# A change to a kernel

A Trainium2 kernel in raw Bass. Each change is traced through the code before it is run; then its result is given, and at the end why.

## The inputs

From the reference program:

~~~python
D_MODEL = 2048
BATCH = 1
SEQ = 256
DEPTH = 1
MIX_WIDTH = D_MODEL
ATTN_WIDTH = MIX_WIDTH // 2
SSM_WIDTH = MIX_WIDTH - ATTN_WIDTH
ATTN_HEAD_DIM = 128
ATTN_HEADS = ATTN_WIDTH // ATTN_HEAD_DIM
MOBA_BLOCK = 256
MOBA_TOPK = 3
Q_CHUNK = 32
SSM_HEAD_DIM = 64
SSM_HEADS = SSM_WIDTH // SSM_HEAD_DIM
SSM_GROUPS = 2
SSM_HEADS_PER_GROUP = SSM_HEADS // SSM_GROUPS
SSM_STATE = 128
SSM_CONV = 4
SSD_CHUNK = 128
XBC_WIDTH = SSM_WIDTH + 2 * SSM_GROUPS * SSM_STATE
IN_COLS = 3 * ATTN_WIDTH + SSM_WIDTH + XBC_WIDTH + SSM_HEADS
SPLIT_POINTS = (ATTN_WIDTH, 2 * ATTN_WIDTH, 3 * ATTN_WIDTH,
                3 * ATTN_WIDTH + SSM_WIDTH, 3 * ATTN_WIDTH + SSM_WIDTH + XBC_WIDTH)
D_FF = 5632
FFN_CONV = 3
EPS = 1e-6
N_META = 16
CONV_W = D_MODEL // 2
N_CONV_GROUPS = 16
CONV_K = 3
RWKV_W = D_MODEL // 2
HEAD_N = 64
N_RWKV_HEADS = RWKV_W // HEAD_N
DECAY_LORA = 96
AAA_LORA = 96
GATE_LORA = 256
FFN_K = 3
RMS_EPS = 1e-6
GN_EPS = 64e-5
DECAY_SCALE = math.exp(-0.5)
def setup_inputs(seed=0):
    out = dict(first_inputs(seed))
    for name, value in second_inputs(seed + 1).items():
        if name != "x":
            out[name + "_2"] = value
    return out
def setup_inputs(seed=0):
    import zlib
    import numpy as np
    out = dict(_drawn_inputs(seed))
    spreads = {}
    factors = {'q_norm_w': 8.0,
     'k_norm_w': 8.0,
     'ssm_norm_w': 3.129,
     'norm2_w': 3.046,
     'ffn_conv_b': 3.011,
     'w_decay_up_2': 126.365,
     'a_up_2': 4.12,
     'a0_2': 3.118,
     'k_k_2': 200.0,
     'k_a_2': 8.184,
     'ln_x_w_2': 200.0,
     'ln_x_b_2': 200.0,
     'meta_tokens_2': 3.142,
     'g_pre_mix_2': 4.021,
     'r_k_2': 7.415,
     'g_post_mix_2': 7.663,
     'g_pre_ffn_2': 5.379,
     'g_post_ffn_2': 7.916,
     'w0_2': 8.0}
    for name, (base, spread) in spreads.items():
        noise = np.random.default_rng([zlib.crc32(name.encode()), seed]).standard_normal(out[name].shape)
        drawn = base * np.exp(spread * noise) if base else spread * noise
        out[name] = __import__('jax').numpy.asarray(drawn.astype(out[name].dtype))
    for name, factor in factors.items():
        out[name] = (out[name] * factor).astype(out[name].dtype)
    return out
~~~

## The kernel

This version passes the check below. Parts that the changes do not touch are left out, as marked.

~~~python
import math
from contextlib import ExitStack
import concourse.bass as bass
from concourse import mybir
ALU = mybir.AluOpType
ACT = mybir.ActivationFunctionType
F32 = mybir.dt.float32
F32R = mybir.dt.float32r
AX_X = mybir.AxisListType.X
P = 128
BIG = 1.0e30
class Semaphores:
    def __init__(self, nc):
        self.nc, self.made = nc, {}
    def __getitem__(self, name):
        if name not in self.made:
            self.made[name] = self.nc.alloc_semaphore(name)
        return self.made[name]
class Tally:
    def __init__(self, sem, names, start=0):
        self.sem, self.names, self.start = sem, names.split(), start
    def at(self, name, again=0):
        return self.sem, again * len(self.names) + (self.start + self.names.index(name) + 1)
# ... lines 24 to 37 left out
):
    _, SEQ, D = x.shape
# ... lines 40 to 50 left out
    RK = 4
# ... lines 52 to 54 left out
    RB = 96
    RC = 32
# ... lines 57 to 66 left out
    stream.phase("out2", 16, 32)
    stream.phase("ffn2", 4 * FCH + 8 * FCH, 24 * FCH)
# ... lines 69 to 86 stand in the diff
        before = HI_NORMS.index(name) if what in ("hi", "lo") else int(name[1])
        return S["norm_" + what], NORM_SIGNALS[what] * before + n
# ... lines 89 to 96 left out
    ident = sb("ident", [P, P])
# ... lines 98 to 104 left out
        at = sum(r[1] for r in rows)
# ... lines 106 to 153 left out
    M = {}
# ... lines 155 to 180 left out
    both = ExitStack()
    M.update(shared([
        ("z", [5, RW, RT], F32),
        ("bonus", [RW, RT], F32), ("low", [4, RT], F32), ("wc", [RW, 9], F32),
    ], both))
# ... lines 186 to 197 stand in the diff
        ("gate_b", [2, T2], F32), ("gate_c", [2, T2], F32),
    ]))
    M.update(shared([("t8", [RW, RT], F32), ("g_up", [2, 1024], F32), ("mixed", [KD, T2], F32)]))
# ... lines 201 to 209 stand in the diff
    def heads(kind, q):
        return Z[:, kind, 2 * q:2 * q + 2]
    def scratch(q):
        return M["low"][:, 0:2] if q else M["bonus"][:, 2:4]
    def over(ap, axis, n):
        wide = ap.unsqueeze(axis)
# ... lines 216 to 223 stand in the diff
    w_in2, w_out2, w_up2, w_dn2 = (unit_rows(w) for w in (w_in_2, w_out_2, w_gate_up_2, w_down_2))
    FIRST_IN2 = ("low", "g", "k0", "r0", "v0")
# ... lines 226 to 248 stand in the diff
        return next(s for s, (a, b) in enumerate(LOOP_ROWS) if b >= 4 * n + 4)
    HI_SLOT = {n: unit_end(n - 4) + 1 for n in range(4, 4 * len(LOOP_IN2) + 4)}
    LO_SLOT = {n: unit_end(n - 4) + 2 for n in range(4, 4 * len(LOOP_IN2) + 4)}
    n_param_loads = {"first_params": 0, "params_landed": 0}
    with nc.Block() as block:
        @block.sync
        def _(sp):
            def load(u, slot, src, wide=256):
                if not isinstance(u, int) or u >= NSLOT:
                    sp.wait_ge(S["lo_done"], u - NSLOT + 1)
                dst = raw[:, slot].rearrange("p (r n) -> p r n", r=RK)[:, :, 0:wide]
                sp.dma_start(dst, src).then_inc(landed[slot], 16)
            def load_group(u, w, c0, wide=256):
                for j in range(4):
                    load(u + j, j, w[j][:, :, bass.ds(c0, wide)], wide)
# ... lines 264 to 327 left out
            for n in range(8):
                g, tt = divmod(n, 2)
# ... lines 330 to 335 left out
        def _(pool):
            def select(out, in_, pattern, op, fill, base, mult):
                pool.wait_ge(S["made"], made[0])
                pool.affine_select(out=out, in_=in_, pattern=pattern, compare_op=op, fill=fill,
                                   base=base, channel_multiplier=mult).then_inc(S["made"], 1)
                made[0] += 1
            made = [0]
            for t, v in ((ones, 1.0), (ident, 1.0), (halves, 1.0)):
                pool.memset(t[:], v).then_inc(S["made"], 1)
# ... lines 345 to 349 left out
            def add_squares(name, sq, T, j):
                pool.wait_ge(*norm_at(name, "sq", j + 1))
                if j > 1:
                    pool.wait_ge(*norm_at(name, "add", j - 1))
                pool.tensor_tensor(sq[:, 0:4, 0:T], sq[:, 0:4, 0:T], sq[:, 4:8, 0:T], ALU.add) \
                    .then_inc(S["norm_add"], 1)
            def fold_squares(name, sq, T):
                pool.wait_ge(*norm_at(name, "add", 3))
                pool.tensor_tensor(sq[:, 0:2, 0:T], sq[:, 0:2, 0:T], sq[:, 2:4, 0:T], ALU.add) \
                    .then_inc(S["norm_add"], 1)
                pool.wait_ge(*norm_at(name, "add", 4))
# ... lines 361 to 366 left out
            def add_post(before, tc, squares):
                for k in range(KD):
                    pool.wait_ge(S["post_scaled"], before + k + 1)
                    pool.tensor_tensor(resid[:, k, tc], resid[:, k, tc], M["mixed"][:, k, tc],
                                       ALU.add).then_inc(S["post"], 1)
# ... lines 372 to 374 left out
            pool.memset(M["causal"][:], 0.0).then_inc(S["made"], 1)
# ... lines 376 to 389 left out
            pool.memset(M["upto"][:], 1.0).then_inc(S["made"], 1)
# ... lines 391 to 396 left out
            pool.memset(M["scan_keep"][:], 1.0).then_inc(S["made"], 1)
            made[0] += 1
            select(sk, sk, [[0, RT // RC], [1, RC]], ALU.is_gt, 0.0, 0, 0)
            for n in ("m_ldt", "m_lot", "m_r", "m_a", "m_ld"):
                pool.memset(M[n][0:RB], 1.0).then_inc(S["made"], 1)
            made[0] += 5
# ... lines 403 to 409 left out
            same("m_ldt", 16)
            beyond("m_ldt", ALU.is_gt, 1)
            same("m_r", RC)
            beyond("m_r", ALU.is_ge, 1)
            same("m_a", RC)
# ... lines 415 to 424 stand in the diff
                pool.tensor_tensor(heads(Z_B, q), heads(Z_B, q), M["kk_cur"][:], ALU.mult) \
                    .then_inc(S["b_made"], 1)
# ... lines 427 to 429 left out
                pool.tensor_tensor(heads(Z_B, q), heads(Z_B, q), heads(Z_K, q), ALU.mult) \
# ... lines 431 to 436 left out
        def _(act):
            def hi(u, slot):
# ... lines 439 to 442 left out
                act.activation(w_hi[:, slot], raw[:, slot], ACT.Copy).then_inc(S["hi_done"], 1)
# ... lines 444 to 451 left out
            def square(name, src, sq, j, tc):
                if j >= 2:
                    act.wait_ge(*norm_at(name, "add", j - 1))
# ... lines 455 to 512 left out
            act.activation(act_hi[:, 0:8, TC1], proj[:, 0:8], ACT.Copy).then_inc(S["mix_hi"], 1)
# ... lines 514 to 566 left out
            for g in range(2):
                act.wait_ge(S["yn_done"], 4 * g + 4)
                act.activation(act_hi[:, 8 + 4 * g:12 + 4 * g, TC1],
                               proj[:, 32 + 4 * g:36 + 4 * g], ACT.Copy).then_inc(S["mix_hi"], 1)
# ... lines 571 to 581 left out
            def ffn(name, norm, lead, cc, cb, vals, last_step):
# ... lines 583 to 597 left out
                def product_hi(i, u_down, dst):
# ... lines 599 to 601 left out
                    act.activation(dst[:], M["ff"][:], ACT.Copy).then_inc(S["ff_ffhi"], 1)
# ... lines 603 to 682 left out
            def side_act():
                for q in range(1, 4):
                    e = GROUP_END[LOOP_IN2.index(f"k{q}")]
# ... lines 686 to 692 left out
            def serve():
                for n, s in HI_SLOT.items():
                    if s == now[0]:
                        hi(uc + n, n % 4)
                next(side, None)
# ... lines 698 to 703 stand in the diff
                               psum[0:RB, 6, 0:256].rearrange("p (h k) -> p h k", k=64),
                               ACT.Copy).then_inc(S["rw_scalar"], 1)
                act.activation(M["b_tok"][0:RB], psum[0:RB, 6, 256:512], ACT.Copy) \
                    .then_inc(S["rw_scalar"], 1)
# ... lines 708 to 734 stand in the diff
                if s >= N_SLOT:
                    hi(uc + n, n % 4)
# ... lines 737 to 742 left out
            act.activation(act_hi[:, 0:8], y_conv, ACT.Copy).then_inc(S["mix_hi"], 1)
# ... lines 744 to 746 left out
            act.activation(t8[:], Z[:, Z_A], ACT.Square).then_inc(S["gn_sq"], 1)
# ... lines 748 to 757 left out
            act.activation(act_hi[:, 8:16], Z[:, Z_A, :, PAD:RT], ACT.Copy).then_inc(S["mix_hi"], 1)
# ... lines 759 to 767 left out
            act.wait_ge(*norm_at("n3", "add", 5))
# ... lines 769 to 777 left out
        def _(dve):
            def lo(u, slot):
                dve.wait_ge(S["hi_done"], u + 1)
                dve.tensor_tensor(w_lo[:, slot], raw[:, slot], w_hi[:, slot].bitcast(F32),
                                  ALU.subtract).then_inc(S["lo_done"], 1)
# ... lines 783 to 787 left out
            def leave(u_end, pair, dst, T, rows_=P, how="scaled", single=False):
                dve.wait_ge(S["unit_used"], u_end)
                src = bank_pair(pair, T, rows_)
                if single:
                    src = psum[0:rows_, 2 * pair, 0:T]
                if how == "scaled":
                    r = rstd[0:rows_, 0:T] if single else over(rstd[0:rows_, 0:T], 1, 2)
                    ins = dve.tensor_tensor(dst, src, r, ALU.mult)
                elif how == "added":
                    ins = dve.tensor_tensor(dst, src, dst, ALU.add)
# ... lines 798 to 800 left out
            def rstd_of(name, T, width, eps):
                dve.wait_ge(*norm_at(name, "ss", 1))
                dve.tensor_scalar(rstd[:, 0:T], psum[:, 7, 0:T], 1.0 / width, eps, ALU.mult,
                                  ALU.add).then_inc(S["norm_ms"], 1)
# ... lines 805 to 818 left out
            def link(ins):
                links[0] += 1
                ins.then_inc(S["dve_links"], 1)
                dve.wait_ge(S["dve_links"], links[0])
# ... lines 823 to 826 left out
            dve.tensor_copy(M["packs"][0:8, 0].rearrange("p (b e) -> p b e", b=2),
                            over(head_par[0:8, 4:6], 2, 64)).then_inc(S["d_placed"], 1)
            for n in range(8):
                tt, g = divmod(n, 4)
# ... lines 831 to 876 left out
            dve.wait_ge(S["made"], MADE_CAUSAL)
# ... lines 878 to 916 left out
            dve.tensor_tensor(act_lo[:, 0:8, TC1], proj[:, 0:8], act_hi[:, 0:8, TC1].bitcast(F32),
                              ALU.subtract).then_inc(S["mix_lo"], 1)
# ... lines 919 to 934 left out
            for i in range(6):
                if i == 1:
# ... lines 937 to 941 left out
                    for c in range(2):
                        cs = slice(c * CH, c * CH + CH)
                        dve.tensor_tensor_scan(s_[5][:, cs], ones[0:16, 0:CH], s_[4][:, cs], 0.0,
                                               ALU.mult, ALU.add).then_inc(S["dt_cum"], 1)
# ... lines 946 to 949 left out
                for k in range(1, 4):
                    for n in (2 * i, 2 * i + 1):
# ... lines 952 to 956 left out
                        dve.scalar_tensor_tensor(
                            out=cv, in0=proj[:, 32 + n, 0:T1 - k],
                            scalar=col(c_sconv + 12 * (3 - k) + n), in1=cv, op0=ALU.mult,
                            op1=ALU.add).then_inc(S["sc_taps"], 1)
# ... lines 961 to 974 left out
            for n in range(4):
                c, half = divmod(n, 2)
                dve.wait_ge(S["xs_turned"], n + 1)
                bank = (7, 4, 5, 6)[n]
                xt = psum[:, bank].rearrange("p (h k) -> p h k", k=64)
                hs = slice(8 * half, 8 * half + 8)
                dst = M["xdt"][:, c, 512 * half:512 * half + 512]
# ... lines 982 to 984 left out
                if c == 0:
                    dst = M["xdte"][:, 512 * half:512 * half + 512]
# ... lines 987 to 1062 left out
            for g in range(2):
                dve.wait_ge(S["mix_hi"], 2 + g)
                dve.tensor_tensor(act_lo[:, 8 + 4 * g:12 + 4 * g, TC1],
                                  proj[:, 32 + 4 * g:36 + 4 * g],
                                  act_hi[:, 8 + 4 * g:12 + 4 * g, TC1].bitcast(F32),
                                  ALU.subtract).then_inc(S["mix_lo"], 1)
# ... lines 1069 to 1074 left out
            def ffn(name, norm, lead, cc, vals, acc, last_step):
# ... lines 1076 to 1078 left out
                T = T1 + lead
# ... lines 1080 to 1163 left out
            dve.memset(Z[:, :, :, 0:PAD], 0.0).then_inc(S["pads"], 1)
# ... lines 1165 to 1198 left out
            def k_finish(q):
# ... lines 1200 to 1206 left out
                for j in range(2):
                    dve.tensor_scalar(tmp[:, j], heads(Z_B, q)[:, j], -1.0, col(c_ka + 2 * q + j),
                                      ALU.add, ALU.mult).then_inc(S["ka_made"], 1)
# ... lines 1210 to 1237 left out
                    link(dve.tensor_copy(M["wc"][:], Z[:, Z_R].rearrange(
                        "p a (c t) -> p a c t", t=RC)[:, :, :, RC - 1]))
                dve.tensor_tensor(heads(Z_R, q), heads(Z_R, q), rc[:], ALU.mult) \
                    .then_inc(S["q_ready"], 1)
            def v_shift(q):
# ... lines 1243 to 1248 left out
                for j in range(2):
                    dve.scalar_tensor_tensor(
                        out=t[:, j, PAD:RT], in0=tmp[:, j, 0:T2], scalar=col(c_mu + 16 + 2 * q + j),
                        in1=t[:, j, PAD:RT], op0=ALU.mult, op1=ALU.add).then_inc(S["v_made"], 1)
# ... lines 1253 to 1275 left out
            dve.wait_ge(S["made"], MADE_SCAN)
            for n in range(4):
                lo(u + 16 + n, n)
                for t in (2 * n, 2 * n + 1):
                    dve.wait_ge(S["low_out"], t + 1)
                    did(dve.tensor_tensor_scan(Z[:, Z_R, t], M["scan_keep"][:], Z[:, Z_K, t], 0.0,
                                               ALU.mult, ALU.add))
            after_own()
            dve.tensor_tensor(Z[:, Z_A], Z[:, Z_R], Z[:, Z_K], ALU.subtract) \
# ... lines 1285 to 1288 left out
            dve.wait_ge(S["evicted"], g0 + 4)
            at_once(r_finish(0))
# ... lines 1291 to 1306 stand in the diff
            gate_b, gate_c = M["gate_b"], M["gate_c"]
            now = [0]
            def leave_loop(n):
                kind, q = LOOP_IN2[n][0], int(LOOP_IN2[n][1])
                v = uc + 4 * n + 4
                if kind == "k":
                    leave(v, 0, kc[:, :, PAD:RT], T2)
                elif kind == "r":
                    leave(v, 0, rc[:, :, PAD:RT], T2)
                elif kind == "v":
                    leave(v, 0, heads(Z_V, q)[:, :, PAD:RT], T2)
                elif kind == "b":
# ... lines 1319 to 1321 left out
                elif kind == "c":
# ... lines 1323 to 1328 left out
            def conv_taps(q):
                y = y_conv[:, 2 * q:2 * q + 2]
                for k in range(3):
                    for p in range(2):
# ... lines 1333 to 1338 left out
                        dve.scalar_tensor_tensor(out=yp[:, k:T2], in0=gate_c[:, p, 0:T2 - k],
                                                 scalar=c, in1=yp[:, k:T2], op0=ALU.mult,
                                                 op1=ALU.add).then_inc(S["cv_step"], 1)
# ... lines 1342 to 1344 left out
            def side_dve():
                yield from v_shift(0)
                yield
                for n, name in enumerate(LOOP_IN2):
                    kind, q, e = name[0], int(name[1]), GROUP_END[n]
# ... lines 1350 to 1368 left out
                    elif kind == "h":
# ... lines 1370 to 1372 left out
            def serve():
                if now[0] in GROUP_END:
                    leave_loop(GROUP_END.index(now[0]))
                next(side, None)
                for n, s in LO_SLOT.items():
                    if s == now[0]:
                        lo(uc + n, n % 4)
                now[0] += 1
            for it in range(12):
                q, tt = divmod(it, 3)
                if tt == 0:
# ... lines 1384 to 1423 stand in the diff
                dve.wait_ge(*rw_pe.at("zm", it))
                dve.tensor_copy(zz[0:RB].rearrange("p h k -> p (h k)"),
                                psum[0:RB, 5, 0:512]).then_inc(S["rw_vector"], 1)
# ... lines 1427 to 1459 stand in the diff
            at_once(side)
            for n, s in LO_SLOT.items():
# ... lines 1462 to 1464 left out
            rk_a = Z[:, Z_A]
            u, g0 = stream.unit0["out2"], stream.group0["out2"]
            dve.wait_ge(S["mix_hi"], 4)
            dve.tensor_tensor(act_lo[:, 0:8], y_conv, act_hi[:, 0:8].bitcast(F32),
                              ALU.subtract).then_inc(S["mix_lo"], 1)
            dve.wait_ge(S["rw_end"], 12)
            for j in range(8):
                dve.wait_ge(S["gn_mean"], j + 1)
                ya = rk_a[:, j, PAD:RT]
                dve.scalar_tensor_tensor(out=ya, in0=psum[:, 4 + j % 4, 0:T2], scalar=-1.0 / 64,
                                         in1=ya, op0=ALU.mult, op1=ALU.add) \
# ... lines 1476 to 1483 left out
            for j in range(8):
                dve.wait_ge(S["gn_ss"], j + 1)
                dve.tensor_scalar(t8[:, j], psum[:, 4 + j % 4, 0:RT], 1.0 / 64, GN_EPS, ALU.mult,
                                  ALU.add).then_inc(S["gn_used"], 1)
# ... lines 1488 to 1506 left out
            dve.tensor_tensor(act_lo[:, 8:16], rk_a[:, :, PAD:RT], act_hi[:, 8:16].bitcast(F32),
                              ALU.subtract).then_inc(S["mix_lo"], 1)
# ... lines 1509 to 1540 left out
            for n in range(8):
                g, tt = divmod(n, 2)
# ... lines 1543 to 1546 left out
        def _(pe):
# ... lines 1548 to 1587 left out
            def sum_over(name, T):
                pe.wait_ge(*norm_at(name, "add", 5))
                pe.matmul(psum[:, 7, 0:T], ones[:], ss_part[:, 0:T], start=True, stop=True) \
                    .then_inc(S["norm_ss"], 1)
            pe.wait_ge(S["made"], MADE_CONSTS)
            pe.wait_ge(S["x_landed"], 48)
            for n in range(8):
                tt, g = divmod(n, 4)
# ... lines 1596 to 1703 left out
            for n in range(4):
                c, half = divmod(n, 2)
                bank = (7, 4, 5, 6)[n]
# ... lines 1707 to 1823 left out
                    kk_sums(0)
                unit(u + 16 + j, j, g0 % 2, act_hi, act_lo, 4 * j, T2, j == 0, j == 3)
# ... lines 1826 to 1836 stand in the diff
                bonus_sums(0)
                for q in range(1, 4):
                    while now[0] < GROUP_END[LOOP_IN2.index(f"k{q}")] + 5:
                        yield
                    kk_sums(q)
                    while now[0] < GROUP_END[LOOP_IN2.index(f"r{q}")] + 8:
# ... lines 1843 to 1845 left out
            def fill():
                next(side, None)
                for k in range(*LOOP_ROWS[now[0]]):
                    n, j, r = k // 16, k % 16 // RK, k % RK
                    if j == 0 and r == 0:
                        pe.wait_ge(S["evicted"], gc + n)
                    if r == 0:
                        pe.wait_ge(S["lo_done"], uc + 4 * n + j + 1)
                    mm = unit_row(j, 0, act_hi, act_lo, 4 * j, T2, j == 0, j == 3, r)
                    if r == RK - 1:
                        mm.then_inc(S["unit_used"], 1)
# ... lines 1857 to 1883 stand in the diff
                    pe.wait_ge(S["v_made"], 2 * q + 2)
                for kinds, bank in (((Z_A, Z_B), 6), ((Z_K, Z_V), 7)):
                    for a, kind in enumerate(kinds):
                        for p in range(2):
                            at = P * (2 * a + p)
                            mm = pe.transpose(psum[0:RB, bank, at:at + P],
# ... lines 1890 to 1980 stand in the diff
            t8 = M["t8"]
# ... lines 1982 to 2013 left out
            for n in range(8):
                g, tt = divmod(n, 2)
# ... lines 2016 to 2031 left out
def kernel(**inputs):
# ... lines 2033 to 2037 left out
    for name in _INS:
        a = np.ascontiguousarray(inputs[name])
        arrays[f"in_{name}"] = a
        args.append(nc.dram_tensor(f"in_{name}", a.shape, mybir.dt.from_np(a.dtype),
                                   kind="ExternalInput").ap())
# ... lines 2043 to 2047 left out
~~~

## The check

Each version is built for the chip and then run in the instruction-level simulator with its race detector on. The run must end, and the outputs must be finite and agree with the reference within bounds. A version can fail by a data race, a semaphore race, a deadlock, NaN or inf, wrong values, a read of memory that it has not written, or a refusal by the build. The simulator fills memory that was never written with NaN and refuses most reads of bytes that still belong to an earlier tile. The race detector takes semaphore waits and drains, with what follows from them, as order. Queue order serves between TensorE's matmuls and transposes, except in the row-tile case below; on another engine it does not order a compute instruction's write after an earlier compute instruction's read, whatever the distance. It also counts as data races, when nothing orders them, two engines on one PSUM bank and 32-partition quadrant, reads included; two matmuls from different row tiles of one tiling mode into one bank and quadrant; and two Pool instructions in which different Q7 cores both read or both write the same 16 partitions, the cores being counted from each operand's start partition. A wait on an engine's compute instruction covers its earlier compute instructions. Most reads of SBUF or PSUM bytes last written under another tensor's name are refused, padding included.

## Change 1, to the kernel above

~~~diff
--- before.py
+++ after.py
@@ -69,18 +69,17 @@
     chunks_before = {"ffn1": 0, "ffn2": FCH}
     S = Semaphores(nc)
     landed = [S[f"raw_landed_{j}"] for j in range(NSLOT)]
-    rw_pe = Tally(S["rw_tensor"], "lt ak l tab tkv l2 l2t akv l4 l4t p2m l8 p3m p4m y1 zm xm rum "
-                                  "mtm step0 step1 step2")
-    rw_dve = Tally(S["rw_vector"], "ldt lot rbt akt rkt p1 ld l2_out l4t_out p2 p3 p4 z u ru mt0 "
-                                   "mt1")
-    rw_act = Tally(S["rw_scalar"], "rhs_a b_tok kv l2t_out rhs_v l4_out l8_out y1_out")
+    rw_pe = Tally(S["rw_tensor"], "l ak l2 l2t tab tkv l4 l4t p2m akv l8 p3m p4m y1 zm xm um "
+                                  "step0 step1 step2")
+    rw_dve = Tally(S["rw_vector"], "ldt ld lot rbt akt rkt p1 l2_out l4t_out p2 p3 p4 z u ru mt")
+    rw_act = Tally(S["rw_scalar"], "l2t_out rhs_a b_tok kv l4_out rhs_v l8_out y1_out")
     ssd_pe = Tally(S["ssd_tensor"], "dt_turned cb_made b_turned")
     ssd_dve = Tally(S["ssd_vector"], "dt_w dt_rows cb_masked b_placed")
     MADE_CONSTS = 6
     MADE_CAUSAL = MADE_CONSTS + 3
     MADE_UPTO = MADE_CAUSAL + 2
     MADE_SCAN = MADE_UPTO + 2
-    MADE_RWKV = MADE_SCAN + 5 + 2 + 2 + 2 + 2 + 4 + 1
+    MADE_RWKV = MADE_SCAN + 5 + 12 + 8 + 1 + 3
     NORM_SIGNALS = dict(sq=4, add=5, ss=1, ms=1, inv=1, rstd=1, hi=16, lo=16)
     HI_NORMS = ("n0", "n1", "n2", "n4")
     def norm_at(name, what, n):
@@ -186,12 +185,12 @@
     M.update(shared([("squares3", [8, T2], F32), ("w_low", [2, 1024], F32),
                      ("scan_keep", [RT], F32)]))
     M.update(shared([
-        ("ldt", [4, RB], F32), ("lot", [4, RB], F32), ("rbt", [4, RB], F32),
-        ("akt", [4, RB], F32), ("rkt", [4, RB], F32), ("ld", [4, RB], F32),
-        ("p1", [4, RB], F32), ("l2", [4, RB], F32), ("l2t", [4, RB], F32),
+        *[(n, [4, RC], F32) for n in ("ldt", "lot", "rbt", "akt", "rkt", "ld", "l2", "l2t", "l4",
+                                      "l4t", "l8", "p1", "p2", "p3", "p4")],
         ("rhs", [4, P], F32), ("y1", [4, P], F32), ("uu", [2, 4, 64], F32),
         ("b_tok", [2 * P], F32), ("kv_tok", [2, 2 * P], F32), ("ru", [2, RB], F32),
-        ("mt", [3, 2, P], F32), ("state", [2, P], F32),
+        ("mt", [3, 2, 64], F32), ("state", [2, 64], F32),
+        ("ident32", [RC], F32), ("ident64", [64], F32),
         ("m_ldt", [RB], F32), ("m_lot", [RB], F32), ("m_r", [RB], F32), ("m_a", [RB], F32),
         ("m_ld", [RB], F32),
         ("k_cur", [2, RT], F32), ("kk_cur", [2, RT], F32), ("r_cur", [2, RT], F32),
@@ -201,9 +200,8 @@
     both.close()
     proj = M["proj"]
     psum = nc.alloc_psum_tensor("psum", [P, 8, 512], F32)
-    l8, p2, p3, p4 = M["l2"], M["ld"], M["p1"], M["ldt"]
     y_sq = M["diag"][:].rearrange("p a (b t) -> p (a b) t", t=T1)
-    l4, l4t, zz = M["akt"], M["l2t"], M["rhs"]
+    zz = M["rhs"]
     Z = M["z"]
     Z_A, Z_R, Z_B, Z_K, Z_V = range(5)
     y_conv = Z[:, Z_R, :, PAD:RT]
@@ -216,8 +214,11 @@
         shape = list(wide.shape)
         shape[axis] = n
         return wide.to_broadcast(shape)
-    def four(bank):
-        return psum[0:RB, bank, 0:4 * RB].rearrange("p (h t) -> p h t", t=RB)
+    def four(bank, at):
+        return psum[0:RB, bank, at:at + 4 * RC].rearrange("p (h t) -> p h t", t=RC)
+    AT_LT, AT_L, AT_P2 = 0, 128, 128
+    AT_RU, AT_MT, AT_ST, AT_Y = 0, 64, 192, 320
+    STEP_BANK = 5
     def unit_rows(w):
         return w.rearrange("(j r p) n -> j p r n", r=RK, p=P)
     w_in1, w_out1, w_up1, w_dn1 = (unit_rows(w[0]) for w in (w_in, w_out, w_up, w_down))
@@ -226,23 +227,24 @@
     LOOP_IN2 = ("k1 r1 v1 b0 c0 h0 k2 r2 v2 b1 c1 h1 k3 r3 v3 b2 c2 h2 b3 c3 h3").split()
     LOOP_IN2 = LOOP_IN2[0:5] + "k2 r2 v2 h0 b1".split() + "k3 r3 v3 c1 h1".split() + LOOP_IN2[15:]
     IN2_COLUMN = dict(b=0, c=1024, h=2048, r=3072, k=4096, v=5120)
-    SLOTS = 17
+    SLOTS = 12
     N_SLOT = 12 * SLOTS
     def rows_by_slot():
-        table, ends, at = [], [], 0
+        table, ends, at, want = [], [], 0, 0
         upto_q = [80, 160, 240, 336]
         for n in range(N_SLOT):
             it, s = divmod(n, SLOTS)
-            want = (2, 2, 2, 1, 2, 1, 1, 2, 2, 2, 2, 2, 2, 1, 1, 1, 2)[s] if it < 9 else \
-                (3, 2, 2, 2, 2, 2, 1, 2, 2, 2, 2, 2, 2, 2, 1, 1, 3)[s]
-            k = min(want, 16 - at % 16, upto_q[it // 3] - at)
+            want += (2, 2, 2, 2, 3, 2, 2, 2, 3, 2, 2, 3)[s] if it < 9 else \
+                (3, 3, 3, 2, 3, 3, 2, 3, 3, 2, 2, 3)[s]
+            want = min(want, upto_q[it // 3])
             if s == SLOTS - 1 and it % 3 == 2:
-                k = upto_q[it // 3] - at
+                want = upto_q[it // 3]
+            k = min(want - at, 16 - at % 16)
             table.append((at, at + k))
             at += k
             if k and at % 16 == 0:
                 ends.append(n)
-        assert len(ends) == len(LOOP_IN2)
+        assert at == 336 and len(ends) == len(LOOP_IN2)
         return table, ends
     LOOP_ROWS, GROUP_END = rows_by_slot()
     def unit_end(n):
@@ -415,10 +417,21 @@
             beyond("m_a", ALU.is_gt, 1)
             same("m_ld", 16)
             beyond("m_ld", ALU.is_gt, -1)
-            pool.wait_ge(S["made"], made[0])
-            pool.tensor_tensor(M["m_lot"][0:RB], M["m_a"][0:RB], M["m_ldt"][0:RB], ALU.subtract) \
-                .then_inc(S["made"], 1)
-            assert made[0] + 1 == MADE_RWKV
+            def plus(dst, a, b, op=ALU.add):
+                pool.wait_ge(S["made"], made[0])
+                pool.tensor_tensor(dst, a, b, op).then_inc(S["made"], 1)
+                made[0] += 1
+            def fold(m):
+                plus(m[0:RB, 0:RC], m[0:RB, 0:RC], m[0:RB, RC:2 * RC])
+                plus(m[0:RB, 0:RC], m[0:RB, 0:RC], m[0:RB, 2 * RC:RB])
+            for n in ("m_ldt", "m_r", "m_a", "m_ld"):
+                fold(M[n])
+            plus(M["m_lot"][0:RB, 0:RC], M["m_a"][0:RB, 0:RC], M["m_ldt"][0:RB, 0:RC], ALU.subtract)
+            i32 = M["ident32"][0:RB]
+            plus(i32, ident[0:RB, 0:RC], ident[0:RB, RC:2 * RC])
+            plus(i32, i32, ident[0:RB, 2 * RC:RB])
+            plus(M["ident64"][:], ident[:, 0:64], ident[:, 64:P])
+            assert made[0] == MADE_RWKV
             for q in range(4):
                 pool.wait_ge(S["kk_made"], q + 1)
                 pool.wait_ge(S["ka_made"], 2 * q + 2)
@@ -698,6 +711,8 @@
                 now[0] += 1
             for it in range(12):
                 serve()
+                act.wait_ge(*rw_pe.at("l2t", it))
+                act.activation(M["l2t"][0:RB], four(5, 0), ACT.Copy).then_inc(S["rw_scalar"], 1)
                 serve()
                 act.wait_ge(*rw_pe.at("tab", it))
                 act.activation(M["rhs"][0:RB, :, 0:64],
@@ -708,27 +723,21 @@
                 act.wait_ge(*rw_pe.at("tkv", it))
                 act.activation(M["kv_tok"][0:RB].rearrange("p a b -> p (a b)"),
                                psum[0:RB, 7, 0:512], ACT.Copy).then_inc(S["rw_scalar"], 1)
-                serve()
-                act.wait_ge(*rw_pe.at("l2t", it))
-                act.activation(M["l2t"][0:RB], four(5), ACT.Copy).then_inc(S["rw_scalar"], 1)
-                serve()
+                act.wait_ge(*rw_pe.at("l4", it))
+                act.activation(M["l4"][0:RB], four(5, 0), ACT.Copy).then_inc(S["rw_scalar"], 1)
                 act.wait_ge(*rw_pe.at("akv", it))
                 act.activation(M["rhs"][0:RB, :, 64:P],
-                               psum[0:RB, 6, 0:256].rearrange("p (h k) -> p h k", k=64),
+                               psum[0:RB, 7, 0:256].rearrange("p (h k) -> p h k", k=64),
                                ACT.Copy).then_inc(S["rw_scalar"], 1)
                 serve()
-                act.wait_ge(*rw_pe.at("l4", it))
-                act.activation(l4[0:RB], four(4), ACT.Copy).then_inc(S["rw_scalar"], 1)
-                serve()
                 act.wait_ge(*rw_pe.at("l8", it))
-                act.activation(l8[0:RB], four(4), ACT.Copy).then_inc(S["rw_scalar"], 1)
-                serve()
+                act.activation(M["l8"][0:RB], four(5, 0), ACT.Copy).then_inc(S["rw_scalar"], 1)
                 serve()
                 serve()
                 act.wait_ge(*rw_pe.at("y1", it))
                 act.activation(M["y1"][0:RB].rearrange("p h k -> p (h k)"),
                                psum[0:RB, 4, 0:512], ACT.Copy).then_inc(S["rw_scalar"], 1)
-                for _ in range(9, SLOTS):
+                for _ in range(5, SLOTS):
                     serve()
             assert now[0] == N_SLOT
             for n, s in HI_SLOT.items():
@@ -1291,16 +1300,18 @@
             leave(u + 20, g0 % 2, heads(Z_V, 0)[:, :, PAD:RT], T2)
             lo_group(u + 20)
             mt, st, ru = M["mt"], M["state"], M["ru"]
-            link(dve.memset(mt[:], 0.0))
             dve.wait_ge(S["made"], MADE_RWKV)
             def heads4(name):
                 return M[name][0:RB].rearrange("s (p e) t -> s e p t", e=2)
             def mask4(name):
-                m = M[name][0:RB]
+                m = M[name][0:RB, 0:RC]
                 return over(over(m, 1, 2), 1, 2)
-            def masked(dst, banks, at, wide, mask):
-                src = psum[0:RB, banks:banks + 2, 0:2 * wide] \
-                    .rearrange("s e (p w) -> s e p w", p=2)[:, :, :, at:at + RB]
+            def masked(dst, bank, at, mask, part=None):
+                src = psum[0:RB, bank:bank + 2, at:at + 64 if part is None else at + 128]
+                if part is None:
+                    src = src.rearrange("s e (p t) -> s e p t", p=2)
+                else:
+                    src = src.rearrange("s e (p a t) -> s e p a t", p=2, a=2)[:, :, :, part]
                 dve.tensor_tensor(heads4(dst), src, mask4(mask), ALU.mult) \
                     .then_inc(S["rw_vector"], 1)
             uc, gc = u + 20, g0 + 5
@@ -1384,40 +1395,34 @@
                     if q:
                         dve.wait_ge(S["rw_end"], it)
                     dve.memset(st[:], 0.0).then_inc(S["rw_s"], 1)
-                dve.wait_ge(*rw_pe.at("lt", it))
-                masked("ldt", 4, 0, 192, "m_ldt")
-                masked("lot", 4, 0, 192, "m_lot")
-                masked("rbt", 4, RB, 192, "m_r")
+                dve.wait_ge(*rw_pe.at("l", it))
+                masked("ldt", 4, AT_LT, "m_ldt", 0)
+                masked("ld", 4, AT_L, "m_ld")
+                masked("lot", 4, AT_LT, "m_lot", 0)
+                masked("rbt", 4, AT_LT, "m_r", 1)
                 dve.wait_ge(*rw_pe.at("ak", it))
-                masked("akt", 6, 0, 192, "m_a")
-                masked("rkt", 6, RB, 192, "m_r")
+                masked("akt", 6, 0, "m_a", 0)
+                masked("rkt", 6, 0, "m_r", 1)
                 dve.wait_ge(*rw_dve.at("ldt", it))
-                dve.tensor_tensor(M["p1"][0:RB], M["ldt"][0:RB], over(ident[0:RB, 0:RB], 1, 4),
+                dve.tensor_tensor(M["p1"][0:RB], M["ldt"][0:RB], over(M["ident32"][0:RB], 1, 4),
                                   ALU.add).then_inc(S["rw_vector"], 1)
                 serve()
-                dve.wait_ge(*rw_pe.at("l", it))
-                masked("ld", 4, 0, RB, "m_ld")
+                dve.wait_ge(*rw_pe.at("l2", it))
+                dve.tensor_copy(M["l2"][0:RB], four(4, 0)).then_inc(S["rw_vector"], 1)
                 serve()
-                serve()
-                dve.wait_ge(*rw_pe.at("l2", it))
-                dve.tensor_copy(M["l2"][0:RB], four(4)).then_inc(S["rw_vector"], 1)
-                serve()
-                serve()
-                dve.wait_ge(*rw_pe.at("l4t", it))
-                dve.tensor_copy(l4t[0:RB], four(5)).then_inc(S["rw_vector"], 1)
                 dve.wait_ge(*rw_pe.at("p2m", it))
-                dve.tensor_tensor(p2[0:RB], four(7), M["p1"][0:RB], ALU.add) \
+                dve.tensor_copy(M["l4t"][0:RB], four(4, 0)).then_inc(S["rw_vector"], 1)
+                dve.tensor_tensor(M["p2"][0:RB], four(4, AT_P2), M["p1"][0:RB], ALU.add) \
                     .then_inc(S["rw_vector"], 1)
-                serve()
                 serve()
                 dve.wait_ge(*rw_pe.at("p3m", it))
                 dve.wait_ge(*rw_dve.at("p2", it))
-                dve.tensor_tensor(p3[0:RB], four(6), p2[0:RB], ALU.add) \
+                dve.tensor_tensor(M["p3"][0:RB], four(4, 0), M["p2"][0:RB], ALU.add) \
                     .then_inc(S["rw_vector"], 1)
                 serve()
                 dve.wait_ge(*rw_pe.at("p4m", it))
                 dve.wait_ge(*rw_dve.at("p3", it))
-                dve.tensor_tensor(p4[0:RB], four(7), p3[0:RB], ALU.add) \
+                dve.tensor_tensor(M["p4"][0:RB], four(4, 0), M["p3"][0:RB], ALU.add) \
                     .then_inc(S["rw_vector"], 1)
                 serve()
                 serve()
@@ -1427,33 +1432,32 @@
                 serve()
                 dve.wait_ge(*rw_pe.at("xm", it))
                 dve.tensor_tensor(M["uu"][0:RB].rearrange("p a h k -> p h a k"),
-                                  psum[0:RB, 6, 0:512].rearrange("p (h a k) -> p h a k", h=4, a=2),
+                                  psum[0:RB, 4, 0:512].rearrange("p (h a k) -> p h a k", h=4, a=2),
                                   M["y1"][0:RB].rearrange("p h (a k) -> p h a k", a=2), ALU.add) \
                     .then_inc(S["rw_vector"], 1)
                 serve()
-                dve.wait_ge(*rw_pe.at("rum", it))
-                dve.tensor_tensor(ru[:], psum[:, 7, 0:192].rearrange("p (a t) -> p a t", a=2),
-                                  heads(Z_R, q)[:, :, RB * tt:RB * tt + RB], ALU.add) \
-                    .then_inc(S["rw_vector"], 1)
-                dve.wait_ge(*rw_pe.at("mtm", it))
-                for e in range(2):
-                    h = slice(64 * e, 64 * e + 64)
-                    src = psum[h, 4:7, 0:256].rearrange("p c (a k) -> p c a k", a=2)[:, :, :, h]
-                    dve.tensor_tensor(mt[h, :, :, h], src, over(over(ident[h, h], 1, 2), 1, 3),
-                                      ALU.add).then_inc(S["rw_vector"], 1)
-                serve()
+                dve.wait_ge(*rw_pe.at("um", it))
+                steps = psum[:, STEP_BANK:STEP_BANK + 3]
+                dve.tensor_tensor(
+                    ru[:].rearrange("k p (c t) -> k p c t", t=RC),
+                    steps[:, :, AT_RU:AT_RU + 64].rearrange("k c (p t) -> k p c t", p=2),
+                    heads(Z_R, q)[:, :, RB * tt:RB * tt + RB].rearrange(
+                        "k p (c t) -> k p c t", t=RC), ALU.add).then_inc(S["rw_vector"], 1)
+                dve.tensor_tensor(
+                    mt[:], steps[:, :, AT_MT:AT_MT + 128].rearrange("k c (p j) -> k c p j", p=2),
+                    over(over(M["ident64"][:], 1, 2), 1, 3), ALU.add).then_inc(S["rw_vector"], 1)
                 serve()
                 for c in range(3):
                     dve.wait_ge(*rw_pe.at(f"step{c}", it))
-                    for e in range(2):
-                        h = slice(64 * e, 64 * e + 64)
-                        src = psum[h, 4 + c, 0:256].rearrange("p (a k) -> p a k", a=2)[:, :, h]
-                        w = M["wc"][h, 2 * q:2 * q + 2, 3 * tt + c:3 * tt + c + 1]
-                        dve.tensor_tensor(st[h, :, h], src, w.to_broadcast([64, 2, 64]),
-                                          ALU.mult).then_inc(S["rw_s"], 1)
+                    w = M["wc"][:, 2 * q:2 * q + 2, 3 * tt + c:3 * tt + c + 1]
+                    dve.tensor_tensor(
+                        st[:], steps[:, c, AT_ST:AT_ST + 128].rearrange("k (p j) -> k p j", p=2),
+                        w.to_broadcast([P, 2, 64]), ALU.mult).then_inc(S["rw_s"], 1)
                     if c == 2:
-                        dve.tensor_copy(heads(Z_A, q)[:, :, RB * tt:RB * tt + RB],
-                                        psum[:, 7, 256:448].rearrange("p (a t) -> p a t", a=2)) \
+                        dve.tensor_copy(
+                            heads(Z_A, q)[:, :, RB * tt:RB * tt + RB].rearrange(
+                                "k p (c t) -> k p c t", t=RC),
+                            steps[:, :, AT_Y:AT_Y + 64].rearrange("k c (p t) -> k p c t", p=2)) \
                             .then_inc(S["rw_end"], 1)
                     serve()
             assert now[0] == N_SLOT
@@ -1826,11 +1830,15 @@
             uu, mt, st = M["uu"], M["mt"], M["state"]
             b_tok, kv, ru = M["b_tok"], M["kv_tok"], M["ru"]
             halfp = [slice(64 * e, 64 * e + 64) for e in range(2)]
-            def each_head(lhs, rhs_, bank, wide=RB):
+            chunk = [slice(RC * c, RC * c + RC) for c in range(3)]
+            def each_tile(lhs, rhs_, bank, at, wide=RC):
                 for h in range(4):
-                    mm = pe.matmul(psum[0:RB, bank, wide * h:wide * h + wide], lhs[0:RB, h],
-                                   rhs_(h), start=True, stop=True)
+                    for s in chunk:
+                        mm = pe.matmul(psum[s, bank, at + wide * h:at + wide * h + wide],
+                                       lhs[s, h], rhs_(s, h), start=True, stop=True)
                 mm.then_inc(S["rw_tensor"], 1)
+            def tile_of(name):
+                return lambda s, h: M[name][s, h]
             uc, gc = u + 20, g0 + 5
             now = [0]
             def side_pe():
@@ -1857,27 +1865,31 @@
                 now[0] += 1
             for it in range(12):
                 q, tt = divmod(it, 3)
-                def z_at(kind, e, p):
-                    return Z[halfp[e], kind, 2 * q + p, RB * tt:RB * tt + RB]
-                def a_and_r(e, p):
-                    return Z[halfp[e], Z_A:Z_R + 1, 2 * q + p, RB * tt:RB * tt + RB]
+                def z_at(kind, e, p, c, n=1):
+                    t = RB * tt + RC * c
+                    z = Z[halfp[e], kind:kind + n, 2 * q + p, t:t + RC]
+                    return z if n > 1 else z[:, 0]
                 if it:
                     pe.wait_ge(S["rw_end"], it)
                 if tt == 0:
                     pe.wait_ge(S["q_ready"], 3 * q + 3)
-                for kind, bank in ((Z_B, 4), (Z_K, 6)):
+                def scores(lhs, rhs, n, bank, at):
                     for p in range(2):
-                        for e in range(2):
-                            mm = pe.matmul(psum[0:RB, bank + e, 192 * p:192 * p + 192],
-                                           z_at(kind, e, p), a_and_r(e, p), start=True, stop=True)
-                    mm.then_inc(S["rw_tensor"], 1)
+                        for c in range(3):
+                            for e in range(2):
+                                o = at + RC * n * p
+                                mm = pe.matmul(psum[chunk[c], bank + e, o:o + RC * n],
+                                               z_at(lhs, e, p, c), z_at(rhs, e, p, c, n),
+                                               start=True, stop=True)
+                    return mm
+                assert Z_R == Z_A + 1
+                scores(Z_B, Z_A, 2, 4, AT_LT)
+                scores(Z_A, Z_B, 1, 4, AT_L).then_inc(S["rw_tensor"], 1)
+                scores(Z_K, Z_A, 2, 6, 0).then_inc(S["rw_tensor"], 1)
                 fill()
                 pe.wait_ge(*rw_dve.at("rbt", it))
-                for p in range(2):
-                    for e in range(2):
-                        mm = pe.matmul(psum[0:RB, 4 + e, RB * p:RB * p + RB],
-                                       z_at(Z_A, e, p), z_at(Z_B, e, p), start=True, stop=True)
-                mm.then_inc(S["rw_tensor"], 1)
+                each_tile(M["ldt"], tile_of("ld"), 4, 0)
+                each_tile(M["ld"], tile_of("ldt"), 5, 0)
                 fill()
                 pe.wait_ge(*rw_dve.at("rkt", it))
                 if tt == 0:
@@ -1890,91 +1902,72 @@
                                               Z[:, kind, 2 * q + p, RB * tt:RB * tt + RB],
                                               ident[:])
                     mm.then_inc(S["rw_tensor"], 1)
+                pe.wait_ge(*rw_act.at("l2t_out", it))
+                pe.wait_ge(*rw_dve.at("l2_out", it))
+                each_tile(M["l2t"], tile_of("l2"), 5, 0)
+                each_tile(M["l2"], tile_of("l2t"), 4, 0)
+                each_tile(M["l2"], tile_of("p1"), 4, AT_P2)
                 fill()
-                pe.wait_ge(*rw_dve.at("ld", it))
-                each_head(M["ldt"], lambda h: M["ld"][0:RB, h], 4)
-                each_head(M["ld"], lambda h: M["ldt"][0:RB, h], 5)
-                fill()
-                pe.wait_ge(*rw_act.at("b_tok", it))
                 pe.wait_ge(*rw_act.at("kv", it))
-                each_head(M["akt"], lambda h: kv[0:RB, 1, 64 * h:64 * h + 64], 6, 64)
-                fill()
-                pe.wait_ge(*rw_dve.at("l2_out", it))
-                pe.wait_ge(*rw_act.at("l2t_out", it))
-                pe.wait_ge(*rw_dve.at("p1", it))
-                each_head(M["l2t"], lambda h: M["l2"][0:RB, h], 4)
-                each_head(M["l2"], lambda h: M["l2t"][0:RB, h], 5)
-                each_head(M["l2"], lambda h: M["p1"][0:RB, h], 7)
-                fill()
+                each_tile(M["akt"], lambda s, h: kv[s, 1, 64 * h:64 * h + 64], 7, 0, 64)
                 pe.wait_ge(*rw_act.at("l4_out", it))
-                pe.wait_ge(*rw_dve.at("l4t_out", it))
-                each_head(l4t, lambda h: l4[0:RB, h], 4)
-                fill()
                 pe.wait_ge(*rw_dve.at("p2", it))
-                pe.wait_ge(*rw_act.at("rhs_v", it))
-                each_head(l4, lambda h: p2[0:RB, h], 6)
+                each_tile(M["l4t"], tile_of("l4"), 5, 0)
+                each_tile(M["l4"], tile_of("p2"), 4, 0)
                 fill()
                 pe.wait_ge(*rw_act.at("l8_out", it))
                 pe.wait_ge(*rw_dve.at("p3", it))
-                each_head(l8, lambda h: p3[0:RB, h], 7)
+                each_tile(M["l8"], tile_of("p3"), 4, 0)
                 fill()
                 pe.wait_ge(*rw_dve.at("p4", it))
-                each_head(p4, lambda h: M["rhs"][0:RB, h], 4, P)
+                pe.wait_ge(*rw_act.at("rhs_v", it))
+                each_tile(M["p4"], tile_of("rhs"), 4, 0, P)
                 fill()
                 pe.wait_ge(*rw_act.at("y1_out", it))
-                each_head(M["lot"], lambda h: M["y1"][0:RB, h], 5, P)
+                each_tile(M["lot"], tile_of("y1"), 5, 0, P)
                 fill()
                 pe.wait_ge(*rw_dve.at("z", it))
-                each_head(p4, lambda h: zz[0:RB, h], 6, P)
+                each_tile(M["p4"], tile_of("rhs"), 4, 0, P)
                 fill()
                 pe.wait_ge(*rw_dve.at("u", it))
-                for p in range(2):
-                    for e in range(2):
-                        h = 2 * p + e
-                        mm = pe.matmul(psum[halfp[e], 7, RB * p:RB * p + RB],
-                                       uu[0:RB, 0, h], M["rbt"][0:RB, h],
-                                       start=(p == 0), stop=True, skip_group_check=True)
-                mm.then_inc(S["rw_tensor"], 1)
+                def by_head(lhs, rhs, at, wide, start=False, stop=False):
+                    for p in range(2):
+                        for c in range(3):
+                            for e in range(2):
+                                o = psum[halfp[e], STEP_BANK + c, at + wide * p:
+                                         at + wide * p + wide]
+                                mm = pe.matmul(o, lhs(chunk[c], 2 * p + e), rhs(chunk[c], 2 * p + e),
+                                               start=start and p == 0, stop=stop,
+                                               skip_group_check=True)
+                    return mm
+                def tok(t, k):
+                    return lambda s, h: t[s, k, 64 * h:64 * h + 64]
+                def u_part(k):
+                    return lambda s, h: uu[s, k, h]
+                def b_part(s, h):
+                    return b_tok[s, 64 * h:64 * h + 64]
+                by_head(u_part(0), tile_of("rbt"), AT_RU, RC, True, True)
+                by_head(u_part(0), b_part, AT_MT, 64, False, True)
+                by_head(u_part(1), tile_of("rbt"), AT_Y, RC)
+                by_head(tok(kv, 1), tile_of("rkt"), AT_Y, RC)
+                by_head(b_part, u_part(1), AT_ST, 64)
+                by_head(tok(kv, 0), tok(kv, 1), AT_ST, 64).then_inc(S["rw_tensor"], 1)
+                fill()
+                pe.wait_ge(*rw_dve.at("mt", it))
                 for c in range(3):
-                    rows32 = slice(RC * c, RC * c + RC)
+                    pe.wait_ge(S["rw_s"], 10 * q + 1 + 3 * tt + c)
                     for p in range(2):
-                        mm = pe.matmul(psum[:, 4 + c, P * p:P * p + P],
-                                       uu[rows32, 0, 2 * p:2 * p + 2].rearrange("p h k -> p (h k)"),
-                                       b_tok[rows32, P * p:P * p + P],
-                                       start=True, stop=True)
-                mm.then_inc(S["rw_tensor"], 1)
-                fill()
-                pe.wait_ge(*rw_dve.at("ru", it))
-                for p in range(2):
-                    for e in range(2):
-                        h = 2 * p + e
-                        o = psum[halfp[e], 7, 256 + RB * p:256 + RB * p + RB]
-                        pe.matmul(o, uu[0:RB, 1, h], M["rbt"][0:RB, h], start=(p == 0),
-                                  stop=False, skip_group_check=True)
-                        pe.matmul(o, kv[0:RB, 1, 64 * h:64 * h + 64], M["rkt"][0:RB, h],
-                                  start=False, stop=False, skip_group_check=True)
-                fill()
-                pe.wait_ge(*rw_dve.at("mt1", it))
-                for c in range(3):
-                    rows32 = slice(RC * c, RC * c + RC)
+                        for e in range(2):
+                            at = AT_Y + RC * p
+                            pe.matmul(psum[halfp[e], STEP_BANK + c, at:at + RC], st[halfp[e], p],
+                                      ru[halfp[e], p, RC * c:RC * c + RC], start=False, stop=True,
+                                      skip_group_check=True)
                     for p in range(2):
-                        o = psum[:, 4 + c, P * p:P * p + P]
-                        pe.matmul(o, b_tok[rows32, P * p:P * p + P],
-                                  uu[rows32, 1, 2 * p:2 * p + 2], start=(p == 0),
-                                  stop=False, skip_group_check=True)
-                        pe.matmul(o, kv[rows32, 0, P * p:P * p + P],
-                                  kv[rows32, 1, P * p:P * p + P], start=False, stop=False,
-                                  skip_group_check=True)
-                for c in range(3):
-                    pe.wait_ge(S["rw_s"], 19 * q + 1 + 6 * tt + 2 * c)
-                    for p in range(2):
-                        at = 256 + RB * p + RC * c
-                        pe.matmul(psum[:, 7, at:at + RC], st[:, p],
-                                  ru[:, p, RC * c:RC * c + RC], start=False, stop=True,
-                                  skip_group_check=True)
-                    for p in range(2):
-                        mm = pe.matmul(psum[:, 4 + c, P * p:P * p + P], mt[:, c, p], st[:, p],
-                                       start=False, stop=True, skip_group_check=True)
+                        for e in range(2):
+                            at = AT_ST + 64 * p
+                            mm = pe.matmul(psum[halfp[e], STEP_BANK + c, at:at + 64],
+                                           mt[halfp[e], c, p], st[halfp[e], p], start=False,
+                                           stop=True, skip_group_check=True)
                     mm.then_inc(S["rw_tensor"], 1)
                     fill()
             assert now[0] == N_SLOT
~~~

### Trace

1. Inventory, in diff order.
- Tally lists for `rw_pe`, `rw_dve`, `rw_act`, and `MADE_RWKV`.
- The shared group: fifteen `[4, RC]` tiles, `mt`/`state` narrowed, `ident32`/`ident64` added.
- Aliases dropped; `four(bank, at)`; AT_ columns; `STEP_BANK = 5`.
- `SLOTS = 12` and `rows_by_slot`.
- Pool: `plus`, `fold`, identities.
- ACT: evictions moved to banks 5 and 7, fewer `serve()`.
- DVE: `masked` by `part`, new evictions, `ru`/`mt`/`st` from banks 5..7.
- PE: `each_tile`, `scores`, `by_head`, per-head steps; `rw_s` base `10 * q`.

2. Do the tallies match issue order?
- PE: l, ak, l2, l2t, tab, tkv, l4, l4t, p2m, akv, l8, p3m, p4m, y1, zm, xm, um, step0..2. That is the list.
- DVE: ldt, ld, lot, rbt, akt, rkt, p1, l2_out, l4t_out, p2, p3, p4, z, u, ru, mt: 16, as listed.
- ACT: l2t_out, rhs_a, b_tok, kv, l4_out, rhs_v, l8_out, y1_out. The first two `scores` calls and the first five `by_head` calls carry no increment, so each name has exactly one.

3. `MADE_RWKV`: five memsets, 12 selects (the old 2+2+2+2+4), eight folds, one subtraction, three identity adds. `plus` waits for `made[0]`, then raises it, so each in-place fold follows its producer. `same` confines each mask to its diagonal block, so adding three column blocks yields the local mask. The identity adds give t mod 32 and t mod 64. All operands start at partition 0, so each Q7 core keeps its own partitions.

4. Do the moved masks land on live bytes? `scan_keep` belongs to the preceding group, read by DVE before the loop, while Pool writes the masks right after it. If successive groups share a base, with T2 = 272 and RT = 288 the preceding group ends at 8704 + 8192 + 1152 = 18048. New group: 15 x 512 = 7680; rhs 9728; y1 11776; uu 13824; b_tok 14848; kv 16896; ru 17664; mt 19200; state 19712; ident32 19840; ident64 20096; masks to 22016. Everything written early lies above 18048. `ru` and `mt` overlap `scan_keep`, but the early memset of `mt` is gone and both are now written inside the loop, after the scans. The allocator and Pool's wait on still older tenants are left out.

5. Slot counts.
- PE fills: ak, l2t, p2m, p3m, p4m, y1, zm, xm, um, three steps: 12.
- ACT: 1, 2 (after l2t), 3 (after akv), 4 and 5 (after l8), then `range(5, SLOTS)`: 12.
- DVE: p1, l2, p2, p3, p4 twice, z, u, mt, three steps: 12.
- Rows: 27 per trip for `it < 9`, 81 capped at 80 per q; the last q has 99 capped at 96. Total 336, in 21 groups.

6. Can the fill slots deadlock? A group starts one slot or more after the previous ended, so PE fill t needs at most DVE serve t-1. Fill 2 needs serve 1 (after l2, issued before fill 1); fill 3 needs serve 2 (p2m, before fill 2); fill 8 needs serve 7 (xm, before fill 7); fill 9 needs serve 8 (um). All available. ACT serve 2 follows akv, issued after fill 2, which needs earlier serves only. `HI_SLOT` and `LO_SLOT` are one and two slots after a unit's end, while three units, 12 rows, come before that slot is reused. The side generators are partly left out: k1 ends near slot 7, r1 near 14, v1 near 21, before q = 1 at slot 36.

7. Different row tiles into one bank and quadrant? `each_tile` reads rows 32c and writes quadrant c, so row tile and quadrant go together. `scores` uses rows 64e and bank + e, so a bank sees one row tile. `by_head` uses rows 32c and bank 5 + c, again one per bank. Steps use rows 64e and output `halfp[e]`. Between `by_head` and steps, `pe.wait_ge(*rw_dve.at("mt", it))` follows DVE's wait on um. The collision condition of the Trainium skill's PSUM page is avoided.

8. Bank reuse between engines.
- l2/l2t write 4 and 5 after rbt, which covers ldt, ld, lot.
- Transposes write 6 and 7 after rkt.
- l4 writes 5 after l2t_out; l4t/p2m write 4 after l2_out.
- akv writes 7 after kv; l8 writes 5 after l4_out; p3m writes 4 after p2.
- y1 writes 4 after p4; zm writes 5 with l8_out already awaited; xm writes 4 with y1_out awaited.
- um writes 5..7 after u (z read bank 5), kv (bank 6 earlier in ACT's order) and rhs_v (bank 7).
- The next trip waits for `rw_end`, whose copy is DVE's last read of banks 4 to 7 in a trip.

9. Written bits. `by_head(u_part(0), tile_of("rbt"), AT_RU, RC, True, True)` sets start at p = 0 for each bank and half, clearing that bank's bits there. Everything after is start=False on columns 0–63, 64–191, 192–319, 320–383. The first touch overwrites, later ones accumulate. No further start clears the Y or ST sums.

10. `rw_s`: one memset plus nine state writes per q. For q = 0 the waits are 1, 2, 3, then 4; the last is 30 + 1 + 6 + 2 = 39, and 39 increments precede it. Step c writes bank 5 + c, while the DVE read of bank 4 + c must finish first. DVE rewrites `st` only after step c, whose reads of `st` are done. The memset at q = 1 waits for `rw_end`.

11. Shapes and layout. `scores` with n = 2 puts A and R at `64 * p`; `masked` splits `(p a t)` and takes `part`. AT_L has width 32 per p, and `part is None` reads 64 columns. `mt` is [k, c, p, j] against `[P, 3, 2, 64]`. Each DVE instruction has one PSUM input. The step's lhs `mt[halfp[e], c, p]` gives mt^T st per head, with the former off-diagonal zeros simply unneeded. Start partitions 0, 32 and 64 suit the tile rules.

12. First reads. l2, l2t, l4, l4t, l8, p1..p4 are each written on rows 0..95 before use. p1 reaches PE because l2_out follows it. `l4`'s use waits for l4_out, `l4t`'s for p2, later than l4t_out. `rhs` is rewritten by z only after zm, hence after y1 has read it.

13. Weighing: no fault found. The riskiest new access is the row-tiled accumulation in banks 5..7; one row tile per bank in `by_head`, one per output half `halfp[e]` in the steps, and the wait on `mt` between them close it. The remaining doubt is in the left-out side generators under 36 slots per q and in hidden waits on overlaid memory. The forecast is a pass.

Verdict before the run: it passes the check (chance of passing: 77 in 100).

### Result

The version passed the check. It also gave the right result on a Trainium2 chip.

## Why change 1 passed

A near version failed with a data race:

~~~text
PsumBankConflict: PSUM bank conflict (core 0): DVE READ(psum) and the earlier PE WRITE(psum) both use PSUM bank 4, partitions 0-31, and nothing orders them: the earlier instruction is PE instruction #10031 and engine DVE is only synchronized with PE instructions through #10012.
Prior Instruction I-10305 :  PE Matmult out=[dt.float32@psum_set+2240:[[4096, 32], [1, 64]]] in=[dt.float32@z_set+288:[[11520, 64], [2304, 2], [1, 32]], dt.float32@z_set+7200:[[11520, 64], [1, 32]]] start_tensor_calc=True stop_tensor_calc=True tile_size=(64, 32) tile_position=(0, 0) 
[cut]
~~~

From that version to this one (the hunks that bear on the fault; 5 others are left out):

~~~diff
--- before.py
+++ after.py
@@ -70,8 +70,8 @@
     S = Semaphores(nc)
     landed = [S[f"raw_landed_{j}"] for j in range(NSLOT)]
-    rw_pe = Tally(S["rw_tensor"], "lt l ak tab tkv l2 l2t l4 l4t p2m akv l8 p3m p4m y1 zm xm um "
+    rw_pe = Tally(S["rw_tensor"], "l ak l2 l2t tab tkv l4 l4t p2m akv l8 p3m p4m y1 zm xm um "
                                   "step0 step1 step2")
-    rw_dve = Tally(S["rw_vector"], "ldt ld p1 akt lot rbt rkt l2_out l4t_out p2 p3 p4 z u ru mt")
-    rw_act = Tally(S["rw_scalar"], "rhs_a b_tok kv l2t_out l4_out rhs_v l8_out y1_out")
+    rw_dve = Tally(S["rw_vector"], "ldt ld lot rbt akt rkt p1 l2_out l4t_out p2 p3 p4 z u ru mt")
+    rw_act = Tally(S["rw_scalar"], "l2t_out rhs_a b_tok kv l4_out rhs_v l8_out y1_out")
     ssd_pe = Tally(S["ssd_tensor"], "dt_turned cb_made b_turned")
     ssd_dve = Tally(S["ssd_vector"], "dt_w dt_rows cb_masked b_placed")
@@ -217,7 +217,5 @@
     def four(bank, at):
         return psum[0:RB, bank, at:at + 4 * RC].rearrange("p (h t) -> p h t", t=RC)
-    AT_LT, AT_AK, AT_L, AT_L2 = 0, 128, 256, 320
-    AT_L4, AT_L4T = 256, 384
-    AT_P2, AT_L8, AT_P3, AT_P4 = 0, 128, 256, 384
+    AT_LT, AT_L, AT_P2 = 0, 128, 128
     AT_RU, AT_MT, AT_ST, AT_Y = 0, 64, 192, 320
     STEP_BANK = 5
@@ -1310,6 +1307,6 @@
                 m = M[name][0:RB, 0:RC]
                 return over(over(m, 1, 2), 1, 2)
-            def masked(dst, at, mask, part=None):
-                src = psum[0:RB, 4:6, at:at + 64 if part is None else at + 128]
+            def masked(dst, bank, at, mask, part=None):
+                src = psum[0:RB, bank:bank + 2, at:at + 64 if part is None else at + 128]
                 if part is None:
                     src = src.rearrange("s e (p t) -> s e p t", p=2)
@@ -1399,34 +1396,32 @@
                         dve.wait_ge(S["rw_end"], it)
                     dve.memset(st[:], 0.0).then_inc(S["rw_s"], 1)
-                dve.wait_ge(*rw_pe.at("lt", it))
-                masked("ldt", AT_LT, "m_ldt", 0)
                 dve.wait_ge(*rw_pe.at("l", it))
-                masked("ld", AT_L, "m_ld")
+                masked("ldt", 4, AT_LT, "m_ldt", 0)
+                masked("ld", 4, AT_L, "m_ld")
+                masked("lot", 4, AT_LT, "m_lot", 0)
+                masked("rbt", 4, AT_LT, "m_r", 1)
+                dve.wait_ge(*rw_pe.at("ak", it))
+                masked("akt", 6, 0, "m_a", 0)
+                masked("rkt", 6, 0, "m_r", 1)
                 dve.wait_ge(*rw_dve.at("ldt", it))
                 dve.tensor_tensor(M["p1"][0:RB], M["ldt"][0:RB], over(M["ident32"][0:RB], 1, 4),
                                   ALU.add).then_inc(S["rw_vector"], 1)
-                dve.wait_ge(*rw_pe.at("ak", it))
-                masked("akt", AT_AK, "m_a", 0)
-                masked("lot", AT_LT, "m_lot", 0)
-                masked("rbt", AT_LT, "m_r", 1)
-                masked("rkt", AT_AK, "m_r", 1)
                 serve()
                 dve.wait_ge(*rw_pe.at("l2", it))
-                dve.tensor_copy(M["l2"][0:RB], four(4, AT_L2)).then_inc(S["rw_vector"], 1)
+                dve.tensor_copy(M["l2"][0:RB], four(4, 0)).then_inc(S["rw_vector"], 1)
                 serve()
-                dve.wait_ge(*rw_pe.at("l4t", it))
-                dve.tensor_copy(M["l4t"][0:RB], four(7, AT_L4T)).then_inc(S["rw_vector"], 1)
                 dve.wait_ge(*rw_pe.at("p2m", it))
-                dve.tensor_tensor(M["p2"][0:RB], four(6, AT_P2), M["p1"][0:RB], ALU.add) \
+                dve.tensor_copy(M["l4t"][0:RB], four(4, 0)).then_inc(S["rw_vector"], 1)
+                dve.tensor_tensor(M["p2"][0:RB], four(4, AT_P2), M["p1"][0:RB], ALU.add) \
                     .then_inc(S["rw_vector"], 1)
                 serve()
                 dve.wait_ge(*rw_pe.at("p3m", it))
                 dve.wait_ge(*rw_dve.at("p2", it))
-                dve.tensor_tensor(M["p3"][0:RB], four(6, AT_P3), M["p2"][0:RB], ALU.add) \
+                dve.tensor_tensor(M["p3"][0:RB], four(4, 0), M["p2"][0:RB], ALU.add) \
                     .then_inc(S["rw_vector"], 1)
                 serve()
                 dve.wait_ge(*rw_pe.at("p4m", it))
                 dve.wait_ge(*rw_dve.at("p3", it))
-                dve.tensor_tensor(M["p4"][0:RB], four(6, AT_P4), M["p3"][0:RB], ALU.add) \
+                dve.tensor_tensor(M["p4"][0:RB], four(4, 0), M["p3"][0:RB], ALU.add) \
                     .then_inc(S["rw_vector"], 1)
                 serve()
@@ -1879,17 +1874,23 @@
                 if tt == 0:
                     pe.wait_ge(S["q_ready"], 3 * q + 3)
-                def scores(lhs, rhs, n, at):
+                def scores(lhs, rhs, n, bank, at):
                     for p in range(2):
                         for c in range(3):
                             for e in range(2):
                                 o = at + RC * n * p
-                                mm = pe.matmul(psum[chunk[c], 4 + e, o:o + RC * n],
+                                mm = pe.matmul(psum[chunk[c], bank + e, o:o + RC * n],
                                                z_at(lhs, e, p, c), z_at(rhs, e, p, c, n),
                                                start=True, stop=True)
-                    mm.then_inc(S["rw_tensor"], 1)
+                    return mm
                 assert Z_R == Z_A + 1
-                scores(Z_B, Z_A, 2, AT_LT)
-                scores(Z_A, Z_B, 1, AT_L)
-                scores(Z_K, Z_A, 2, AT_AK)
+                scores(Z_B, Z_A, 2, 4, AT_LT)
+                scores(Z_A, Z_B, 1, 4, AT_L).then_inc(S["rw_tensor"], 1)
+                scores(Z_K, Z_A, 2, 6, 0).then_inc(S["rw_tensor"], 1)
+                fill()
+                pe.wait_ge(*rw_dve.at("rbt", it))
+                each_tile(M["ldt"], tile_of("ld"), 4, 0)
+                each_tile(M["ld"], tile_of("ldt"), 5, 0)
+                fill()
+                pe.wait_ge(*rw_dve.at("rkt", it))
                 if tt == 0:
                     pe.wait_ge(S["v_made"], 2 * q + 2)
~~~

Bank 4 is where the near version broke: three score products share the start of each trip, while DVE already reads `masked("ldt", AT_LT, "m_ldt", 0)`.

The near version put all three in banks 4 and 5, signalled `lt` after the first 12 matmuls, and let DVE read at once. Output offset 2240 is bank 4, column 192, that is `AT_AK` 128 plus 64 for p = 1; the operand at 7200 is `Z_K`. Matmul #10031 is 19 after #10012: 12 for `l`, then the seventh of `ak` (p = 1, c = 0, e = 0). The printed part of the message names no DVE instruction, but by this count #10012 is the last matmul of `lt`, and the `ldt` read alone stood between the `lt` and `l` waits.

Here `scores(Z_A, Z_B, 1, 4, AT_L).then_inc(...)` signals after both bank-4 products, `scores(Z_K, Z_A, 2, 6, 0)` goes to banks 6 and 7, and PE waits for `rbt` before writing bank 4 again. The kernel before the change also kept `Z_K` in banks 6 and 7 and waited for `rbt` before the `l` product.

The deciding rule, in the message and in the Trainium skill's PSUM page, is that two engines may not use one bank and quadrant unordered, even at different columns.

The trace in hindsight. Steps 7 to 9 carried the pass. Step 8 covers PE writes after evictions, but does not say why scores issued after the signal cannot meet DVE's bank-4 read: `l` follows both bank-4 products and `Z_K` uses banks 6 and 7.

Step 2 is false in "The first two `scores` calls": only the first lacks an increment; the second carries `l`. Step 5 is false in "99 capped at 96": the last list sums to 32, so three trips give exactly 96.

Step 3 (selects), step 4 (allocator and older tenants) and step 6 (side generators) leaned on left-out lines. The run settles those doubts for this kernel.

To carry over. When several products are packed into one PSUM bank, check that the reader's signal follows the last product written there, and that the next write to that bank and quadrant waits for the read, even where the columns differ.
